# A change to a kernel

A Trainium2 kernel in raw Bass. Each change is traced through the code before it is run; then its result is given, and at the end why.

## The inputs

From the reference program:

~~~python
D_MODEL = 2048
BATCH = 1
SEQ = 512
DEPTH = 1
D_PLE = 256
RMS_EPS = 1e-6
POOL_WINDOWS = (2, 4, 8, 16)
N_POOL_GROUPS = 4
POOL_GROUP_DIM = 128
D_POOL = N_POOL_GROUPS * POOL_GROUP_DIM
N_HEADS = 12
QK_NOPE_DIM = 128
QK_ROPE_DIM = 64
QK_HEAD_DIM = QK_NOPE_DIM + QK_ROPE_DIM
V_HEAD_DIM = 128
Q_LORA_RANK = 512
KV_LORA_RANK = 512
D_ATTN = N_HEADS * V_HEAD_DIM
ROPE_THETA = 10000.0
Q_BLOCK = 128
D_MIX = D_POOL + D_ATTN
D_IN = D_POOL + Q_LORA_RANK + KV_LORA_RANK + QK_ROPE_DIM
PEER_HEADS = 8
PEER_N_KEYS = 128
PEER_N_EXPERTS = PEER_N_KEYS * PEER_N_KEYS
PEER_TOPK = 16
PEER_HALF_DIM = 128
PEER_QUERY_DIM = 2 * PEER_HALF_DIM
PEER_TOKEN_CHUNK = 128
PEER_V_SCALE = 0.5
kernel_name = "hymba_pool_mla_peer_block"
_drawn_inputs = setup_inputs
def setup_inputs(seed: int = 0) -> dict:
    key = jax.random.key(seed)
    ks = jax.random.split(key, 24)
    f32 = jnp.float32
    nrm = lambda k, shape, sc: jax.random.normal(k, shape, f32) * sc
    gain = lambda k, shape: 1.0 + 0.02 * jax.random.normal(k, shape, f32)
    L = DEPTH
    return {
        "x": jax.random.normal(ks[0], (BATCH, SEQ, D_MODEL), f32),
        "p": jax.random.normal(ks[1], (DEPTH, BATCH, SEQ, D_PLE), f32),
        "positions": jnp.broadcast_to(jnp.arange(SEQ, dtype=jnp.int32), (BATCH, SEQ)),
        "mix_norm_g": gain(ks[2], (L, D_MODEL)),
        "w_in": nrm(ks[3], (L, D_MODEL, D_IN), D_MODEL ** -0.5),
        "pool_w": nrm(ks[4], (L, N_POOL_GROUPS, POOL_GROUP_DIM, POOL_GROUP_DIM), POOL_GROUP_DIM ** -0.5),
        "pool_scale": gain(ks[5], (L, D_POOL)),
        "q_norm_g": gain(ks[6], (L, Q_LORA_RANK)),
        "w_uq": nrm(ks[7], (L, Q_LORA_RANK, N_HEADS * QK_HEAD_DIM), Q_LORA_RANK ** -0.5),
        "kv_norm_g": gain(ks[8], (L, KV_LORA_RANK)),
        "w_ukv": nrm(ks[9], (L, KV_LORA_RANK, N_HEADS * (QK_NOPE_DIM + V_HEAD_DIM)), KV_LORA_RANK ** -0.5),
        "w_o": nrm(ks[10], (L, D_MIX, D_MODEL), D_MIX ** -0.5),
        "ffn_norm_g": gain(ks[11], (L, D_MODEL)),
        "peer_wq": nrm(ks[12], (L, D_MODEL, PEER_HEADS * PEER_QUERY_DIM), D_MODEL ** -0.5),
        "peer_sub_keys": nrm(ks[13], (L, PEER_HEADS, 2, PEER_N_KEYS, PEER_HALF_DIM), PEER_HALF_DIM ** -0.5),
        "peer_u": nrm(ks[14], (L, PEER_N_EXPERTS, D_MODEL), D_MODEL ** -0.5),
        "peer_v": nrm(ks[15], (L, PEER_N_EXPERTS, D_MODEL), PEER_V_SCALE),
        "ple_norm_g": gain(ks[16], (L, D_MODEL)),
        "ple_w_gate": nrm(ks[17], (L, D_MODEL, D_MODEL), D_MODEL ** -0.5),
        "ple_w_proj": nrm(ks[18], (L, D_PLE, D_MODEL), D_PLE ** -0.5),
        "final_norm_g": gain(ks[19], (D_MODEL,)),
    }
def setup_inputs(seed=0):
    import zlib
    import numpy as np
    out = dict(_drawn_inputs(seed))
    spreads = {}
    factors = {'pool_scale': 18.488,
     'q_norm_g': 5.738,
     'kv_norm_g': 4.477,
     'ple_norm_g': 64.0,
     'final_norm_g': 8.472,
     'ffn_norm_g': 5.907}
    for name, (base, spread) in spreads.items():
        noise = np.random.default_rng([zlib.crc32(name.encode()), seed]).standard_normal(out[name].shape)
        drawn = base * np.exp(spread * noise) if base else spread * noise
        out[name] = __import__('jax').numpy.asarray(drawn.astype(out[name].dtype))
    for name, factor in factors.items():
        out[name] = (out[name] * factor).astype(out[name].dtype)
    return out
~~~

## The kernel

This version passes the check below. Parts that the changes do not touch are left out, as marked.

~~~python
from contextlib import ExitStack
import concourse.bass as bass
import numpy as np
from concourse import mybir
F32 = mybir.dt.float32
F32R = mybir.dt.float32r
BF16 = mybir.dt.bfloat16
U32 = mybir.dt.uint32
I32 = mybir.dt.int32
ALU = mybir.AluOpType
ACT = mybir.ActivationFunctionType
AX = mybir.AxisListType
P = 128
T = 512
D = 2048
DC = D // P
TC = T // P
# ... lines 18 to 23 left out
PH = 8
TOPK = 16
# ... lines 26 to 28 left out
HK = PH * TOPK
# ... lines 30 to 32 left out
TK = 42
# ... lines 34 to 46 left out
U_ALONE = U_WQ + 2 * PH + 2 * (PH - 1)
# ... lines 48 to 52 left out
U_PEER = U_WQ + 2 * PH + N_GROUPS
PER_GROUP = 7
N_PEER = PER_GROUP * N_GROUPS
U_PROJ = U_PEER + N_PEER
U_AHEAD = U_PEER + 1 + PER_GROUP
N_AHEAD = U_PROJ - U_AHEAD
U_GATE = U_PROJ + 2
C_IDENT, C_IOTA, C_MASK, C_DUP = 0, 128, 256, 384
C_GAIN = 512
G_MIX, G_FFN, G_PLE, G_FIN, G_Q, G_KV, G_POOL = (C_GAIN + o for o in (0, 16, 32, 48, 64, 68, 72))
N_GAIN = 76
TB = 32
N_TB = TW // TB
PUT_TB = P // TB
ONE_TB = N_TB - PUT_TB
OH = 8
# ... lines 69 to 76 stand in the diff
G_DOT = 15
KEPT_GROUPS = N_GROUPS - 1
KEPT = {1: 6, 3: 7}
def build_block(nc, x_t, p_t, positions, gains, consts, rope_cols, pool_inv, w_in, pool_w, w_head, w_v,
                w_o, w_q, keys, u_t, u_rows, v_t, v, w_proj, w_gate, out_t):
    ctx = ExitStack()
    with ctx:
        base = (nc.sbuf_base + 63) // 64 * 64
        h_dram = nc.dram_tensor("spilled_scores", (N_GROUPS, P, TW), F32, kind="Internal").ap()
        g_dram = nc.dram_tensor("gate_matrix", (N_TB, P, NK, TB), F32, kind="Internal").ap()
        def at(name, offset, shape, dtype=F32):
            return nc.alloc_sbuf_tensor_at(name, shape, dtype, offset=base + offset)
        K = 1024
# ... lines 90 to 93 left out
        h_at, one, two, rest = 40 * K, 72 * K, 136 * K, 200 * K
# ... lines 95 to 119 left out
        expert = at("expert", rest + 15 * K, [P, PH, TOPK], U32)
# ... lines 121 to 127 left out
        fold = at("fold", rest + 2 * K + 736, [P, TK])
        expert_c = at("expert_c", rest + 17 * K + 576, [P, PH, TOPK], U32)
# ... lines 130 to 151 left out
        key_p = at("key_p", two + 55 * K, [P, T])
        key_r = at("key_r", two + 57 * K, [P, T])
        pool_wt = at("pool_wt", two + 59 * K, [P, 4, P])
        dup = at("dup", two + 61 * K, [P, P])
        k_all = at("k_all", one, [P, 2 * PH, NK])
        q_f = [at(f"q_f{i}", one + (8 + 2 * i) * K, [P, T]) for i in range(2)]
        s_f = [at(f"s_f{i}", one + (12 + 2 * i) * K, [P, TC, NK]) for i in range(2)]
        s_cut = at("s_cut", one + 16 * K, [P, TC, NK])
        carrier = at("carrier", one + 54 * K, [P, 1])
        cand = at("cand", one + 18 * K, [P, TC, PAIRS_ALL])
# ... lines 162 to 168 stand in the diff
        sel = [at(f"sel{i}", one + (42 + 2 * i) * K, [P, TC, PH, TOPK]) for i in range(3)]
        pair_e = at("pair_e", one + 59 * K, [P, 2, TOPK])
        cell = at("cell", rest + 18 * K + 832, [P, PH, TOPK], U32)
        put_gate = at("put_gate", rest + 19 * K + 320, [P, PH, TOPK])
        t_v = [at(f"t_v{i}", one + 48 * K + 256 * i, [P, TC, TOPK]) for i in range(2)]
        t_i = [at(f"t_i{i}", one + 49 * K + 256 * i, [P, TC, TOPK], U32) for i in range(2)]
        b_v = at("b_v", one + 50 * K, [P, TC, TOPK])
        b_pos = at("b_pos", one + 50 * K + 256, [P, TC, TOPK], U32)
        pos_hl = at("pos_hl", one + 51 * K, [P, 2, TC * TOPK], U32)
        b_exp = at("b_exp", one + 52 * K, [P, TC, TOPK])
# ... lines 179 to 181 left out
        hk_ij = at("hk_ij", one, [P, N_OH, 2 * OH, RUN], BF16)
        hk_g = at("hk_g", one + 3584, [P, N_OH, 3 * OH, RUN], BF16)
        hk_gate = at("hk_gate", one + 8960, [P, N_OH * OH])
# ... lines 185 to 293 left out
        e_scaled, e_gelu, e_gated, e_hi, e_ready = (
            sem(f"e_{n}") for n in ("scaled", "gelu", "gated", "hi", "ready"))
# ... lines 296 to 302 left out
        row_in = [sem(f"row_in{i}") for i in range(4)]
        top_row_in = sem("top_row_in")
        row_done = sem("row_done")
        dots_gelu, mix_ready = sem("dots_gelu"), sem("mix_ready")
        acc_turned, acc_added = sem("acc_turned"), sem("acc_added")
        p_in = sem("p_in")
        p_hi, p_ready = sem("p_hi"), sem("p_ready")
        x3_hi_ready, x3_ready, h3_sq = (sem(f"x3_{n}") for n in ("hi", "ready", "sq"))
        proj_done, act_proj_out, dve_proj_out = sem("proj_done"), sem("act_proj_out"), sem("dve_proj_out")
        gate_pre, gate_sig, gate_mul, h_end = (sem(f"gate_{n}") for n in ("pre", "sig", "mul", "end"))
        end_sq = sem("end_sq")
# ... lines 314 to 320 stand in the diff
            return m if m or not par else GROUP
        def head_block(j):
            return j if j < HEAD_HALF else j - HEAD_HALF + 8
        def chunk(tensor, n):
            if isinstance(n, int):
                return tensor[:, n, :]
            return tensor[:, bass.ds(n, 1), :].rearrange("p a t -> p (a t)")
        def row_slot(k):
            return (k - TOP) % 2 if k < FRONT else (k - FRONT) % 4
        def row_loads(k):
            if k < FRONT:
                return (k - TOP) // 2 + 1
            return (k - FRONT) // 4 + 1 + (EARLY // 2 if row_slot(k) < 2 else 0)
# ... lines 334 to 389 left out
        def quarters_before(q):
            return (q + 1) * 4 * GATE_UNITS // N_OH
        def begun(i):
            return min(q for q in range(N_OH) if quarters_before(q) > 4 * i)
        def ended(i):
            return min(q for q in range(N_OH) if quarters_before(q) >= 4 * i + 4)
        block = ctx.enter_context(nc.Block())
        @block.sync
        def _(sp):
# ... lines 399 to 428 left out
            with sp.Fori(1, N_IN) as n:
# ... lines 430 to 446 left out
            with sp.Fori(0, DC) as n:
# ... lines 448 to 452 left out
            with sp.Fori(1, PH) as i:
# ... lines 454 to 456 left out
            def load_alone(e):
                load_unit(U_ALONE + e, packed(u_t, spilled(2 * (PH - 1) + e) if U_ALONE + e < U_PEER else U_ALONE + e - U_PEER))
            for e in range(PLAIN + 2):
                load_alone(e)
            def store_block(b, s):
                sp.wait_ge(g_out, min((TB // OH) * 2 * (b + 1), 2 * N_OH))
# ... lines 463 to 474 left out
            sp.wait_ge(gates_put, 16 * TOPK * PH)
# ... lines 476 to 492 left out
            def peer_group(g, par, first=False, last=False):
# ... lines 494 to 496 left out
                if not first and not last:
# ... lines 498 to 500 left out
                for q in range(4):
                    load_peer(g, 3 + q - (1 if last else 0), par, v_t, g * 4 + q, first=first)
                    if last and q == 1:
# ... lines 504 to 511 left out
            with sp.Fori(1, N_GROUPS // 2 - 1) as g2:
# ... lines 513 to 515 left out
            peer_group(N_GROUPS - 1, 1, last=True)
            for n in range(2):
                load_unit(U_PROJ + n, packed(w_proj, n))
            with sp.Fori(0, DC) as n:
# ... lines 520 to 526 left out
        def _(pe):
            def passes(out, blk, slot, m_hi, m_lo, first, last):
                pe.matmul(out, w_hi[slot][:, blk, :], m_hi, start=first, stop=False)
                pe.matmul(out, w_hi[slot][:, blk, :], m_lo, start=False, stop=False)
                return pe.matmul(out, w_lo[slot][:, blk, :], m_hi, start=False, stop=last)
# ... lines 532 to 577 left out
            with pe.Fori(0, 2) as i:
# ... lines 579 to 604 left out
            def turn_probs(hd, t):
# ... lines 606 to 608 left out
                elif t >= 2:
# ... lines 610 to 669 left out
            with pe.Fori(0, (HEADS - 2) // 2) as i:
# ... lines 671 to 684 left out
            with pe.Fori(1, DC // 2) as i:
# ... lines 686 to 727 left out
            with pe.Fori(2, PH) as hd:
                query_head(hd)
            def sparse_rows_b(i):
                pe.wait_ge(stage_b_ready, i + 1)
                if i < 2:
                    pe.wait_ge(g_out, 2 * N_OH)
# ... lines 734 to 738 left out
            def alone(e, quarter_done=None):
                spill(2 * (PH - 1) + e, e % 2, U_ALONE + e, (U_ALONE + e) % 2, quarter_done=quarter_done)
            def last_scores(quarter):
                if quarter == 1:
                    pe.wait_ge(s_ready, 2 * PH - 2)
                    key_scores(2 * PH - 1, 1)
# ... lines 745 to 747 left out
            pe.wait_ge(s_ready, 2 * PH - 1)
# ... lines 749 to 753 left out
            pe.wait_ge(topk_step, PER_TOPK * PH)
            pe.wait_ge(s_ready, 2 * PH)
# ... lines 756 to 777 left out
            def gate_unit(i):
                def quarter_done(quarter):
                    for q in range(N_OH):
# ... lines 781 to 783 left out
                if i < GATE_UNITS - 1:
                    spill(2 * (PH - 1) + e, e % 2, U_ALONE + e, (U_ALONE + e) % 2, quarter_done=quarter_done)
# ... lines 786 to 794 left out
            def fold_acc_b():
                for half in range(2):
                    pe.wait_ge(acc_added, 3 + half)
                    for c in range(DC // 2):
                        k = DC // 2 * half + c
                        mm = pe.matmul(bank[6 + half][:, c * TK:(c + 1) * TK], row_acc_b[:, k * P:(k + 1) * P],
                                       fold[:, :], start=True, stop=True)
# ... lines 802 to 808 left out
            def late_product(g, par, u, slot):
                half_in(u, 0)
                half_in(u, 1)
                for i, m in enumerate((0, 3, 1, 2)):
                    if i == 0:
                        pe.wait_ge(e_ready, GROUP * g + GROUP - 1)
                    elif i == 3:
# ... lines 816 to 823 left out
            def free_bank(g, q, c, keeping, first):
# ... lines 825 to 827 left out
                elif not first:
# ... lines 829 to 831 left out
            def second_product(g, par, q, u, slot, first=False, keeping=True, ends=False):
# ... lines 833 to 836 left out
                for c in range(4):
# ... lines 838 to 840 left out
                    elif not holds:
# ... lines 842 to 848 left out
            def peer_group(g, par, first=False, last=False, ends=False):
                keeping = not last
                for k, scaled in enumerate((g * GROUP, g * GROUP + 1, g * GROUP + 3)[:2 if last else 3]):
# ... lines 852 to 856 left out
                    if last:
# ... lines 858 to 862 left out
                for q in range(4):
                    k = 3 + q - (1 if last else 0)
                    u, slot = peer_unit(g, k), place(peer_unit(g, k), peer_slot(k, par))
                    if last and q == 0:
# ... lines 867 to 875 left out
            with pe.Fori(1, N_GROUPS // 2 - 1) as g2:
# ... lines 877 to 879 left out
            peer_group(N_GROUPS - 1, 1, last=True)
            pe.wait_ge(p_ready, 2)
            for n in range(DC):
                u, b = U_PROJ + n // 8, n % 8 * 2
# ... lines 884 to 887 left out
                elif 2 <= n < 6:
# ... lines 889 to 899 left out
            with pe.Fori(1, DC // 2 - 1) as i:
# ... lines 901 to 923 left out
        def _(act):
            def hi(u, slot, halves=(0, 1), n=8, ahead=0):
                slot = place(u, slot)
                for s in halves:
                    act.wait_ge(raw_loaded[s], 16 * u + (16 - 16 * ahead))
                    if s == 0 and not (isinstance(u, int) and u < 2):
                        act.wait_ge(weights_used, u - 1)
                    act.activation(w_hi[slot][:, 8 * s:8 * s + n, :], raw[s][:, 0:n, :], ACT.Copy)\
                       .then_inc(hi_ready, 1)
            def hi_peer(g, k, par, halves=(0, 1), first=False):
                u, slot = peer_unit(g, k), peer_slot(k, par)
                if first:
                    return hi(u, slot, halves)
# ... lines 937 to 951 left out
            for i in range(4):
                if i < 2:
                    hi(0, 0, halves=(i,))
                for c in range(4 * i, 4 * i + 4):
                    if c == 0:
                        act.wait_ge(x_first, 16)
                    elif c == 1 or c % 4 == 0:
# ... lines 959 to 961 left out
            hi(1, 1)
            for c in range(DC):
                if c == 8:
                    hi(2, 0)
                act.activation(sq_x[:, c, :], h[:, c, :], ACT.Square).then_inc(sq_ready, 1)
            hi(3, 1)
            hi(4, 0)
            std(0, rinv)
            hi(5, 1)
# ... lines 971 to 979 left out
            hi(6, 0)
# ... lines 981 to 983 left out
            with act.Fori(0, 2) as i:
                hi(2 * i + 7, 1)
                hi(2 * i + 8, 0)
            latent_sq(1)
            hi(11, 1)
            std(2, rinv_l)
            latent_hi(1)
            hi(12, 0)
            act.wait_ge(key_sum, 1)
            act.activation(key_r[:, :], bank[6][:, :], ACT.Copy).then_inc(key_ready, 1)
            hi(U_HEAD0, U_HEAD0 % 2, n=HEAD_HALF)
# ... lines 995 to 1016 left out
            def head(hd, slot, n=HEAD_HALF):
                u = hd + U_HEAD
                hi(u + 1, 1 - slot, n=n)
# ... lines 1020 to 1025 left out
            hi(U_V, U_V % 2)
            head_q(0)
            head_k(U_HEAD0)
            for n in range(1, N_V):
                hi(U_V + n, (U_V + n) % 2)
# ... lines 1031 to 1034 left out
            hi(U_HEAD + 1, (U_HEAD + 1) % 2, n=HEAD_HALF)
            head_exp(0)
            with act.Fori(0, (HEADS - 2) // 2) as i:
# ... lines 1038 to 1043 left out
            def residual_out(n, k):
                hi(n + U_WO + 1, (U_WO + 1 + k) % 2)
# ... lines 1046 to 1056 left out
            with act.Fori(1, DC // 2) as i:
# ... lines 1058 to 1074 left out
            hi(U_WQ + 1, (U_WQ + 1) % 2)
            std(3, rinv)
            hi(U_WQ + 2, U_WQ % 2)
# ... lines 1078 to 1089 left out
            def choice(i, turning=False):
                u = 4 * i + U_WQ - 2
                hi(u + 1, (U_WQ + 1) % 2)
# ... lines 1093 to 1097 left out
                hi(u + 2, U_WQ % 2)
# ... lines 1099 to 1104 left out
                hi(u + 3, (U_WQ + 1) % 2)
                score_out(2 * i, 0)
                hi(u + 4, U_WQ % 2)
# ... lines 1108 to 1113 left out
            with act.Fori(2, PH) as i:
                choice(i)
            score_out(2 * PH - 1, 1)
            for e in range(PLAIN):
                if e != PLAIN - 2:
                    hi(U_ALONE + e + 1, (U_ALONE + e + 1) % 2)
                if e == 3:
                    act.wait_ge(col_made, 1)
                    act.activation(rinv_col[:, :], bank[2][:, 0:4], ACT.Copy).then_inc(col_made, 1)
                    gates(PH - 1)
                spill(2 * (PH - 1) + e, e % 2, U_ALONE + e)
# ... lines 1125 to 1129 left out
                if e == 5:
                    def spread(i):
                        return bank[i][:, P:P + OH * N_OH].rearrange("p (q t) -> p q t", t=OH).unsqueeze(3)\
                            .to_broadcast([P, N_OH, OH, RUN])
                    act.wait_ge(hk_turned, 3)
                    act.activation(hk_gate[:, :], bank[2][:, P:P + OH * N_OH], ACT.Copy).then_inc(hk_ready, 1)
# ... lines 1136 to 1139 left out
                    act.wait_ge(topk_step, PER_TOPK * PH)
                    hi(U_ALONE + PLAIN - 1, (U_ALONE + PLAIN - 1) % 2, halves=(0,))
                    act.wait_ge(b_cleared, 2)
                    for q in range(SHARE):
                        if q == 2:
                            hi(U_ALONE + PLAIN - 1, (U_ALONE + PLAIN - 1) % 2, halves=(1,))
# ... lines 1146 to 1170 left out
            def hi_half(e, half):
                hi(U_ALONE + e, (U_ALONE + e) % 2, halves=(half,))
            def spill_alone(e):
                spill(2 * (PH - 1) + e, e % 2, U_ALONE + e)
            def g_free(b):
                if b == 0:
                    act.wait_ge(row_done, TOP)
# ... lines 1178 to 1192 left out
            for q in range(N_OH):
                gate_set(q)
            act.wait_ge(g_out, 2 * N_OH)
# ... lines 1196 to 1205 left out
                act.wait_ge(e_scaled, j + 1)
                act.activation(h_g[:, :, :], by_blocks(h_s), ACT.Gelu_apprx_tanh).then_inc(e_gelu, 1)
            def gated_hi(j, a):
                act.wait_ge(e_gated, j + 1)
                act.activation(by_blocks(a_hi[a]), h_a[:, :, :], ACT.Copy).then_inc(e_hi, 1)
            def activate(j, a):
                gelu(j)
                gated_hi(j, a)
            def third_hi(c):
                act.wait_ge(v_added, adds_before(N_GROUPS - 1) + c + 1)
# ... lines 1216 to 1221 stand in the diff
            def peer_group(g, par, first=False, last=False):
                p = g * GROUP + 1
                def between(k, j, a):
                    hi_peer(g, k, par, halves=(0,), first=first)
                    gelu(j)
                    hi_peer(g, k, par, halves=(1,), first=first)
                    gated_hi(j, a)
                if first:
                    act.wait_ge(row_done, FRONT)
                    hi_peer(g, 1, par, first=True)
                    act.wait_ge(g_stored[1], 16 * (ONE_TB // 2))
                    rows_stage_b(1)
                    act.wait_ge(g_done, 2 * N_OH)
# ... lines 1235 to 1244 left out
                if last:
                    activate(p + 2, a_slot(2, par))
                else:
                    between(3, p + 2, a_slot(2, par))
                    if first:
                        rows_evict_b(0)
                        rows_evict_b(1)
                        rows_stage_b(2)
                        rows_stage_b(3)
                    between(4, p + 3, a_slot(0, 1 - par))
                    if first:
                        rows_evict_b(2)
# ... lines 1257 to 1262 stand in the diff
                    elif q and not (first and q == 3):
                        hi_peer(g, 4 + q, par, first=first)
                    elif q:
                        hi_peer(1, 0, 1)
                    if last and q == 1:
# ... lines 1268 to 1278 stand in the diff
                peer_group(2 * g2, 0)
                peer_group(2 * g2 + 1, 1)
            peer_group(G_DOT - 1, 0)
            act.wait_ge(row_done, ALL_ROWS)
            act.activation(mix[:, :], dots[:, :], ACT.Gelu_apprx_tanh, scale=rinv_col[:, 0:1]).then_inc(dots_gelu, 1)
            act.activation(mix_b[:, :], dots_b[:, :], ACT.Gelu_apprx_tanh, scale=rinv_col[:, 2:3]).then_inc(dots_gelu, 1)
            peer_group(G_DOT, 1)
            with act.Fori(G_DOT // 2 + 1, N_GROUPS // 2 - 1) as g2:
                peer_group(2 * g2, 0)
# ... lines 1288 to 1298 stand in the diff
                if more:
                    hi(n + U_GATE + 1, (U_GATE + 1 + k) % 2, ahead=N_AHEAD)
                act.wait_ge(gate_pre, n + 1)
                act.activation(g_sig[:, :], g_pre[:, :], ACT.Sigmoid).then_inc(gate_sig, 1)
                if not more:
                    return
                alone()
                act.wait_ge(h_end, n + 1)
                act.activation(bank[2 + k][:, :], chunk(h, n), ACT.Square).then_inc(end_sq, 1)
            act.wait_ge(gate_pre, 1)
            act.activation(g_sig[:, :], g_pre[:, :], ACT.Sigmoid).then_inc(gate_sig, 1)
            act.wait_ge(h_end, 1)
            act.activation(bank[2][:, :], h[:, 0, :], ACT.Square).then_inc(end_sq, 1)
            with act.Fori(0, (DC - 2) // 2) as i:
# ... lines 1313 to 1318 left out
        def _(dve):
            def lo(u, slot, halves=(0, 1), n=8):
                slot = place(u, slot)
                for s in halves:
                    dve.wait_ge(hi_ready, 2 * u + s + 1)
                    dve.tensor_tensor(w_lo[slot][:, 8 * s:8 * s + n, :], raw[s][:, 0:n, :],
                                      w_hi[slot][:, 8 * s:8 * s + n, :].bitcast(F32), ALU.subtract)\
                       .then_inc(lo_ready, 1)
# ... lines 1327 to 1336 left out
            def inverse(k, buf, n):
                dve.wait_ge(stat_sum, k + 1)
                dve.tensor_scalar(buf[:, :], bank[7][:, :], 1.0 / n, EPS, ALU.mult, ALU.add).then_inc(stat_var, 1)
# ... lines 1340 to 1354 left out
            dve.tensor_reduce(fold[:, :], ident[:, 0:SHARE * TK].rearrange("p (q t) -> p t q", t=TK), AX.X, ALU.add)\
# ... lines 1356 to 1358 left out
            def add_squares(i):
                dve.wait_ge(sq_ready, 4 * i + 4)
                dve.tensor_reduce(x_acc[i][:, :], sq_x[:, 4 * i:4 * i + 4, :].rearrange("p c t -> p t c"), AX.X, ALU.add)\
# ... lines 1362 to 1371 left out
            for i in range(1, 4):
                dve.wait_ge(x_added, 3 + i)
                dve.tensor_tensor(x_acc[0][:, :], x_acc[0][:, :], x_acc[i][:, :], ALU.add).then_inc(x_added, 1)
# ... lines 1375 to 1392 left out
            rope_do(dve.tensor_scalar(turn[:, :], ang[:, :], 1 / two_pi, magic, ALU.mult, ALU.add))
            rope_do(dve.tensor_scalar(turn[:, :], turn[:, :], -magic, None, ALU.add))
            for c in (c1, c2, c3):
                rope_do(dve.scalar_tensor_tensor(ang[:, :], turn[:, :], -c, ang[:, :], ALU.mult, ALU.add))
            rope_do(dve.tensor_scalar(ang[:, :], ang[:, :], rope_c[:, 1:2], None, ALU.add))
            rope_do(dve.tensor_scalar(turn[:, :], ang[:, :], float(np.float32(np.pi)), -two_pi, ALU.is_gt, ALU.mult))
            rope_do(dve.tensor_tensor(ang[:, :], ang[:, :], turn[:, :], ALU.add))
# ... lines 1400 to 1416 left out
            with dve.Fori(0, 2) as i:
# ... lines 1418 to 1483 left out
            with dve.Fori(0, (HEADS - 2) // 2) as i:
# ... lines 1485 to 1492 left out
            def acc_add(a, n, b, squares):
                dve.wait_ge(squares, n + 1)
                dve.wait_ge(acc_step, ACC * a + n + 1)
                dve.tensor_tensor(acc[:, :], acc[:, :], bank[b][:, :], ALU.add).then_inc(acc_step, 1)
            acc_clear()
            dve.wait_ge(x_again, 64)
            with dve.Fori(0, DC // 2) as i:
                for k in range(2):
# ... lines 1501 to 1503 left out
                    dve.tensor_tensor(chunk(h, n), bank[k][:, :], chunk(h, n), ALU.add).then_inc(h_ready, 1)
# ... lines 1505 to 1513 left out
            def step_by_step(done):
                k = [0]
                def step(ins, max_next=False):
                    k[0] += 1
                    ins.then_inc(topk_step, 1)
                    if max_next:
                        before_max(topk_step, done + k[0])
                    else:
                        dve.wait_ge(topk_step, done + k[0])
                return step, k
# ... lines 1524 to 1527 left out
            def top16(step, values, index, src, cut, n, mid=lambda: None, late=lambda: None):
                for t in range(TC):
                    ins = dve.max(values[:, t, 0:8], src[:, t, 0:n])
                step(ins, max_next=True)
# ... lines 1532 to 1534 left out
                step(ins, max_next=True)
# ... lines 1536 to 1538 left out
                step(ins, max_next=True)
# ... lines 1540 to 1542 left out
                step(ins)
            def half_topk(step, n, p, late=lambda: None):
                before_max(s_ready, n + 1)
                top16(step, t_v[p], t_i[p], s_f[p], s_cut, NK, late=late)
                step(dve.tensor_copy(t_if[p][:, :, :], t_i[p][:, :, :]))
            def best_pairs(step, **more):
                runs = [P, TC, FULL, TOPK]
                dve.tensor_tensor(cand[:, :, FULL * TOPK:PAIRS_ALL], t_v[0][:, :, FULL:TOPK],
                                  t_v[1][:, :, 0:1].to_broadcast([P, TC, TOPK - FULL]), ALU.add)
                step(dve.tensor_tensor(cand[:, :, 0:FULL * TOPK].rearrange("p t (a b) -> p t a b", b=TOPK),
                                       t_v[0][:, :, 0:FULL].unsqueeze(3).to_broadcast(runs),
                                       t_v[1][:, :, :].unsqueeze(2).to_broadcast(runs), ALU.add),
                     max_next=True)
                top16(step, b_v, b_pos, cand, cand_cut, PAIRS_ALL, **more)
            def keys_and_gates(step, hd, between=lambda: None):
# ... lines 1558 to 1561 left out
                step(dve.tensor_scalar(pos_hl[:, 1, :], flat, 15, None, ALU.bitwise_and))
                step(dve.scalar_tensor_tensor(low_over[:, :], flat, float(FULL * TOPK), pos_hl[:, 1, :], ALU.is_ge, ALU.mult))
                def in_runs(tile):
                    return tile.unsqueeze(2).to_broadcast([P, TC * TOPK, RUN])
                dve.tensor_tensor(pos_b[:, 0, :, :], in_runs(pos_hl[:, 0, :]), in_runs(low_over[:, :]), ALU.add)
                step(dve.tensor_tensor(pos_b[:, 1, :, :], in_runs(pos_hl[:, 1, :]), in_runs(low_over[:, :]), ALU.subtract))
                runs = [P, TC * TOPK, TOPK // RUN, RUN]
                for p in range(2):
                    dve.tensor_tensor(pick[p][:, :, :].rearrange("p k (a r) -> p k a r", r=RUN),
                                      pos_b[:, p, :, :].unsqueeze(2).to_broadcast(runs),
                                      ranks[:, None, :].to_broadcast([P, TC * TOPK, TOPK])
                                      .rearrange("p k (a r) -> p k a r", r=RUN), ALU.is_equal)\
                       .then_inc(pick_ready, 1)
                dve.wait_ge(pick_ready, 2 * hd + 2)
                for p in range(2):
                    ins = dve.tensor_tensor(
                        picked[p][:, :, :].rearrange("p (t k) m -> p t k m", t=TC),
# ... lines 1579 to 1584 stand in the diff
                def chosen(i):
                    if isinstance(hd, int):
                        return sel[i][:, :, hd, :]
                    return sel[i][:, :, bass.ds(hd, 1), :].rearrange("p t a k -> p t (a k)")
                def of_head(tensor):
                    if isinstance(hd, int):
                        return tensor[:, hd, :]
# ... lines 1592 to 1598 stand in the diff
                                       ALU.mult))
                i_of, j_of = chosen(0), chosen(1)
                dve.scalar_tensor_tensor(of_head(expert), i_of[:, TCD, :], float(NK), j_of[:, TCD, :], ALU.mult, ALU.add)
                dve.scalar_tensor_tensor(of_head(expert_c), i_of[:, TCD - 1, :], float(NK), j_of[:, TCD - 1, :],
                                         ALU.mult, ALU.add)
                dve.scalar_tensor_tensor(pair_e[:, 0, :], j_of[:, 0, :], float(NK * TB),
                                         rope_c[:, 2:3].to_broadcast([P, TOPK]), ALU.mult, ALU.add)
                step(dve.tensor_scalar(pair_e[:, 1, :], i_of[:, 0, :], float(TB), None, ALU.mult))
                step(dve.tensor_tensor(of_head(cell), pair_e[:, 0, :], pair_e[:, 1, :], ALU.add))
            lo(U_WQ + 1, (U_WQ + 1) % 2)
# ... lines 1609 to 1620 left out
            def top_dot(k):
                if isinstance(k, int) and k == 0:
                    dve.wait_ge(rows_out, 4)
                dve.wait_ge(top_row_in, 16 * k + 16)
                dve.scalar_tensor_tensor(top_row[:, :], top_row[:, :], 1.0, x_rows[:, :], ALU.mult, ALU.mult,
                                         accum_out=column(dots, k)).then_inc(row_done, 1)
            def choose_head(i):
                u = 4 * i + U_WQ - 2
                step, k = step_by_step(PER_TOPK * (i - 1))
                half_topk(step, 2 * i - 2, 0, late=lo_half(u + 2, even, 0))
                lo(u + 2, even, halves=(1,))
                query_out(2 * i, 0, u)
                half_topk(step, 2 * i - 1, 1)
                lo(u + 3, odd)
                best_pairs(step, mid=lo_half(u + 4, even, 0), late=lo_half(u + 4, even, 1))
                query_out(2 * i + 1, 1, u + 2)
                if not isinstance(i, int):
                    top_dot(i - 2)
                keys_and_gates(step, i - 1, between=lo_half(u + 5, odd, 0))
                lo(u + 5, odd, halves=(1,))
# ... lines 1641 to 1647 stand in the diff
            lo(U_ALONE + 2, even, halves=(1,))
# ... lines 1649 to 1655 stand in the diff
            dve.tensor_copy(gate_rows[:, :], sel[2][:, TCD, :, :].rearrange("p h k -> p (h k)"))
            def row_dot(k, b, loads, part_b=False):
                dve.wait_ge(row_in[b], 16 * loads)
                got = early_row[b] if isinstance(k, int) and k < FRONT and not part_b else row[b]
                dve.scalar_tensor_tensor(got[:, :], got[:, :], 1.0, (x_rows_b if part_b else x_rows)[:, :],
                                         ALU.mult, ALU.mult,
                                         accum_out=column(dots_b if part_b else dots, k)).then_inc(row_done, 1)
            def row_mix(k, b, loads, before, part_b=False):
                to = row_acc_b if part_b else row_acc
                dve.wait_ge(row_in[b], 16 * loads)
# ... lines 1666 to 1670 left out
                dve.scalar_tensor_tensor(to[:, :], row[b][:, :], column(mix_b if part_b else mix, k), to[:, :],
                                         ALU.mult, ALU.add).then_inc(row_done, 1)
            def early_dot(e):
                k = TOP + e
# ... lines 1675 to 1678 left out
            def split_gates():
# ... lines 1680 to 1683 left out
                for part in range(2):
                    dve.tensor_tensor(gates_left, gates_left, first_of(part), ALU.subtract).then_inc(hk_split, 1)
                    dve.wait_ge(hk_split, 2 * part + 1)
                    dve.tensor_copy(hk_g[:, :, OH * (part + 1):OH * (part + 2), :],
                                    gates_left.unsqueeze(3).to_broadcast([P, N_OH, OH, RUN])).then_inc(hk_split, 1)
                    dve.wait_ge(hk_split, 2 * part + 2)
            def one_hots(q, s):
# ... lines 1691 to 1697 left out
                for part in range(3):
                    ins = dve.tensor_tensor(one_g[s][:, OH * part:OH * (part + 1), :, :], one_ij[s][:, 0:OH, :, :],
# ... lines 1700 to 1705 left out
                lo(U_ALONE + e, (U_ALONE + e) % 2, halves=(half,))
            lo(U_ALONE + 7, (U_ALONE + 7) % 2, halves=(0,))
            one_hots(0, 0)
            lo(U_ALONE + 7, (U_ALONE + 7) % 2, halves=(1,))
            lo(U_ALONE + 8, U_ALONE % 2, halves=(0,))
            early_dot(2)
            lo(U_ALONE + 8, U_ALONE % 2, halves=(1,))
            one_hots(1, 1)
            for q in range(N_OH):
                for i in range(GATE_UNITS):
# ... lines 1716 to 1722 stand in the diff
                    one_hots(q + 2, q % 2)
            def scale(j, m, par, n, u=None, b=None):
                if m == GROUP - 1:
                    dve.wait_ge(h_in[par], 16 * n + 16)
                    dve.tensor_tensor(by_quarters(h_s), h_pre[par][:, :, :], by_quarters(rinv), ALU.mult)\
                       .then_inc(e_scaled, 1)
                    return
                dve.wait_ge(weights_used, u + 1)
                dve.tensor_tensor(h_s[:, :], bank[b][:, 0:TW], rinv[:, 0:TW], ALU.mult).then_inc(e_scaled, 1)
            def gate(j, m, par, n):
# ... lines 1733 to 1742 left out
            def add_acc(i):
                dve.wait_ge(acc_turned, i + 1)
                hc = h[:, 4 * i:4 * i + 4, T - P:T]
                dve.tensor_tensor(hc, bank[6 + i % 2][:, :].rearrange("p (c k) -> p c k", k=P), hc, ALU.add)\
                   .then_inc(acc_added, 1)
            def add_acc_b():
                for half in range(2):
                    dve.wait_ge(acc_turned, 5 + half)
                    hc = h[:, DC // 2 * half:DC // 2 * (half + 1), TD:TD + TK]
                    dve.tensor_tensor(hc, bank[6 + half][:, 0:DC // 2 * TK].rearrange("p (c k) -> p c k", k=TK), hc, ALU.add)\
                       .then_inc(acc_added, 1)
            def peer_group(g, g2, par, first=False, last=False, rows=lambda position: None):
                ends = g == KEPT_GROUPS - 1
                p = g * GROUP + 1
                def lo_half(k, s):
                    if last and k == 6:
                        lo(U_PROJ, U_PROJ % 2, halves=(s,))
                    elif first and k == 7:
# ... lines 1761 to 1770 left out
                if first:
                    lo_half(1, 0)
                    lo_half(1, 1)
                    dve.wait_ge(g_done, 2 * N_OH)
# ... lines 1775 to 1792 left out
                if last:
# ... lines 1794 to 1801 left out
                if last:
                    add_acc(2)
                    add_acc(3)
                keeping = not last
                def add_v(q, c):
# ... lines 1807 to 1810 left out
                    else:
                        dve.wait_ge(weights_used, peer_unit(g, 3 + q - (1 if last else 0)) + 1)
                    hc = h[:, 4 * q + c, 0:TD]
                    out = bank[KEPT[q] if keeping and kept(q, c) else 2 + c]
                    dve.tensor_tensor(hc, out[:, 0:TD], hc, ALU.add).then_inc(v_added, 1)
                for q in range(4):
                    k = 4 + q - (1 if last else 0)
                    chained = q == 0 and not last
# ... lines 1819 to 1823 left out
                    if last and q == 1:
                        add_acc_b()
                    if last and q == 2:
# ... lines 1827 to 1835 left out
                            dve.wait_ge(g_first, 16)
                            dve.wait_ge(g_stored[0], 16 * ((ONE_TB + 1) // 2))
                        gated_lo(p + 3, 0, 1 - par)
                    elif q == 2:
                        rows(9)
                    elif q == 1:
                        rows(7)
                    elif q == 3:
                        rows(11)
                    add_v(q, 2)
                    add_v(q, 3)
# ... lines 1847 to 1852 stand in the diff
                    dve.tensor_tensor(pt_lo[:, c, :], pt[:, c, :], pt_hi[:, c, :].bitcast(F32), ALU.subtract)\
                       .then_inc(p_ready, 1)
            def third_lo(c):
                dve.wait_ge(x3_hi_ready, c + 1)
# ... lines 1857 to 1862 stand in the diff
            def in_group(g, op_a, op_b):
                def row_at(position):
                    if position not in row_positions(g):
                        return
                    n = row_positions(g).index(position)
                    if n in a_places(g):
                        op_a(a_places(g).index(n))
                    else:
                        op_b(b_places(g).index(n))
                return row_at
# ... lines 1873 to 1897 left out
                peer_group(g, g // 2, g % 2, rows=dots_of(g))
            for g in range(G_DOT, N_GROUPS - 1):
                peer_group(g, g // 2, g % 2, rows=mixes_of(g))
            acc_clear()
            peer_group(N_GROUPS - 1, N_GROUPS // 2 - 1, 1, last=True)
            def proj_out(n):
                if n % 8 == 7:
                    dve.wait_ge(weights_used, U_PROJ + n // 8 + 1)
                else:
                    dve.wait_ge(proj_done, n + 1 - n // 8)
# ... lines 1908 to 1921 stand in the diff
            def gate_out(n, k, more=True):
                if more:
                    lo(n + U_GATE + 1, (U_GATE + 1 + k) % 2)
                dve.wait_ge(weights_used, n + U_GATE + 1)
                dve.tensor_tensor(g_pre[:, :], bank[k][:, :], rinv[:, :], ALU.mult).then_inc(gate_pre, 1)
                dve.wait_ge(gate_sig, n + 1)
                dve.tensor_tensor(g_mul[:, :], g_sig[:, :], chunk(proj, n), ALU.mult).then_inc(gate_mul, 1)
                dve.wait_ge(gate_mul, n + 1)
                dve.tensor_tensor(chunk(h, n), chunk(h, n), g_mul[:, :], ALU.add).then_inc(h_end, 1)
                if not isinstance(n, int) or n < DC - 1:
                    acc_add(2, n, 2 + k, end_sq)
            gate_out(0, 0, more=False)
            with dve.Fori(0, (DC - 2) // 2) as i:
# ... lines 1935 to 1937 left out
            dve.tensor_scalar(neg_max[:, :], bank[6][:, 0:2 * TC:2], 1.0 / D, EPS, ALU.mult, ALU.add)
# ... lines 1939 to 1942 left out
            dve.scalar_tensor_tensor(row_sum[:, :], bank[7][:, 0:2 * TC:2], 1.0 / D, neg_max[:, :], ALU.mult, ALU.add)\
# ... lines 1944 to 1955 left out
        def _(pool):
# ... lines 1957 to 1962 left out
            for g, w in enumerate(WINDOWS):
# ... lines 1964 to 1967 left out
                for e in range(g + 1):
                    s = 2 ** e
                    win_do(pool.tensor_tensor(win[i][:, s:T], src[:, s:T], src[:, 0:T - s], ALU.add))
# ... lines 1971 to 1981 left out
            with pool.Fori(1, HEADS // 2) as i:
# ... lines 1983 to 1985 left out
            def put_gate_of(hd, k):
                if k == 0:
                    pool.wait_ge(topk_step, PER_TOPK * (hd + 1))
                    if hd:
                        pool.wait_ge(gates_put, 16 * TOPK * hd)
                pool.indirect_dma_start(g_dram.rearrange("b j i t -> (b j i t)").unsqueeze(1),
                                        bass.IndirectOffsetOnAxis(ap=cell[:, hd, k:k + 1], axis=0),
                                        put_gate[:, hd, k:k + 1], None, compute_op=ALU.add)\
                    .then_inc(gates_put, 16)
            def load_row(n, index=None, table=None):
                b = row_slot(n)
                into = (early_row if n < FRONT else row)[b]
                if n < FRONT:
                    before = n - 2 if n >= TOP + 2 else -1
                elif n < FRONT + 4:
# ... lines 2001 to 2015 left out
                        k = first_b(g) + b_places(g).index(n)
                        index = expert_b[:, k:k + 1]
                    load_row(first_place(g) + n, index, table)
            pool.wait_ge(zeros_stored, 16 * 2 * PUT_TB)
            def load_top(k):
                if k:
                    pool.wait_ge(row_done, k)
                pool.indirect_dma_start(top_row[:, :], None, u_rows,
                                        bass.IndirectOffsetOnAxis(ap=expert[:, k // TOPK, k % TOPK:k % TOPK + 1], axis=0))\
                    .then_inc(top_row_in, 16)
# ... lines 2026 to 2032 stand in the diff
                        pool.wait_ge(weights_used, U_SPARE)
                        load_row(TOP)
                    if hd == PH - 2 and k == TOPK // 2 + 2:
                        load_row(TOP + 1)
            for k in range(2, EARLY):
                for j in range(2):
                    put_gate_of(PH - 1, 2 * k - 4 + j)
                load_row(TOP + k)
            for k in range(2 * EARLY - 4, TOPK):
                put_gate_of(PH - 1, k)
            pool.wait_ge(row_done, FRONT)
            pool.wait_ge(g_done, 2 * N_OH)
# ... lines 2045 to 2071 left out
def kernel(x, p, positions, mix_norm_g, w_in, pool_w, pool_scale, q_norm_g, w_uq, kv_norm_g, w_ukv, w_o,
# ... lines 2073 to 2082 left out
    arrays = {
# ... lines 2084 to 2097 left out
        "keys": a(peer_sub_keys)[0].reshape(2 * PH, NK, P).transpose(2, 0, 1),
# ... lines 2099 to 2113 left out
~~~

## The check

Each version is built for the chip and then run in the instruction-level simulator with its race detector on. The run must end, and the outputs must be finite and agree with the reference within bounds. A version can fail by a data race, a semaphore race, a deadlock, NaN or inf, wrong values, a read of memory that it has not written, or a refusal by the build. The simulator fills memory that was never written with NaN and refuses most reads of bytes that still belong to an earlier tile. The race detector takes semaphore waits and drains, with what follows from them, as order. Queue order serves between TensorE's matmuls and transposes, except in the row-tile case below; on another engine it does not order a compute instruction's write after an earlier compute instruction's read, whatever the distance. It also counts as data races, when nothing orders them, two engines on one PSUM bank and 32-partition quadrant, reads included; two matmuls from different row tiles of one tiling mode into one bank and quadrant; and two Pool instructions in which different Q7 cores both read or both write the same 16 partitions, the cores being counted from each operand's start partition. A wait on an engine's compute instruction covers its earlier compute instructions. Most reads of SBUF or PSUM bytes last written under another tensor's name are refused, padding included.

## Change 1, to the kernel above

~~~diff
--- before.py
+++ after.py
@@ -69,8 +69,8 @@
 N_OH = -(-(TD - P) // OH)
 RUN = 4
 ROWS = HK
-TOP = 7
-EARLY = 8
+TOP = 5
+EARLY = 10
 FRONT = TOP + EARLY
 ROWS_B = -(-HK // SHARE)
 ALL_ROWS = ROWS + ROWS_B
@@ -162,7 +162,8 @@
         cand_cut = at("cand_cut", one + 18 * K + 2304, [P, TC, PAIRS_ALL])
         low_over = at("low_over", one + 51 * K + 512, [P, TC * TOPK], U32)
         pick = [at(f"pick{i}", one + (23 + 2 * i) * K, [P, TC * TOPK, TOPK], BF16) for i in range(2)]
-        picked = [at(f"picked{i}", one + (27 + 2 * i) * K, [P, TC * TOPK, TOPK], BF16) for i in range(2)]
+        picked_both = at("picked_both", one + 27 * K, [P, 2 * TC * TOPK, TOPK], BF16)
+        picked = [picked_both[:, TC * TOPK * i:TC * TOPK * (i + 1), :] for i in range(2)]
         pos_b = at("pos_b", one + 31 * K, [P, 2, TC * TOPK, RUN], BF16)
         ranks = at("ranks", one + 32 * K, [P, TOPK], BF16)
         top_row = at("top_row", one + 33 * K, [P, D])
@@ -314,7 +315,7 @@
         col_var, col_std, col_inv, diag_ready = (sem(n) for n in ("col_var", "col_std", "col_inv", "diag_ready"))
         fin_ready = sem("fin_ready")
         out_stored = sem("out_stored")
-        PER_TOPK = 24
+        PER_TOPK = 25
         ROPE_STEPS = 11
         ACC = DC + 1
         def a_slot(m, par):
@@ -1216,6 +1217,7 @@
                 act.wait_ge(acc_added, 6)
                 act.activation(x2_hi[:, c, :], h[:, c, :], ACT.Copy,
                                scale=gain[:, G_PLE - C_GAIN + c:G_PLE - C_GAIN + c + 1]).then_inc(x3_hi_ready, 1)
+            def third_sq(c):
                 if c >= 2:
                     act.wait_ge(acc_step, ACC + c)
                 act.activation(sq_h[c % 2][:, :], h[:, c, :], ACT.Square).then_inc(h3_sq, 1)
@@ -1257,6 +1259,8 @@
                         rows_evict_b(3)
                 for q in range(4):
                     if last and q == 3:
+                        for c in range(4, 8):
+                            third_hi(c)
                         hi(U_PROJ, U_PROJ % 2, ahead=N_AHEAD)
                     elif last:
                         hi_peer(g, 3 + q, par)
@@ -1268,11 +1272,10 @@
                         act.wait_ge(p_in, 16)
                         for c in range(2):
                             act.activation(pt_hi[:, c, :], pt[:, c, :], ACT.Copy).then_inc(p_hi, 1)
-                    if last and q:
-                        for c in range(2 * q - 2, 2 * q if q < 3 else DC):
+                    if last and 0 < q < 3:
+                        for c in range(2 * q - 2, 2 * q):
                             third_hi(c)
-                            if c == 9:
-                                hi(U_PROJ + 1, (U_PROJ + 1) % 2, ahead=N_AHEAD)
+                            third_sq(c)
             peer_group(0, 0, first=True)
             peer_group(1, 1)
             with act.Fori(1, G_DOT // 2) as g2:
@@ -1288,11 +1291,22 @@
                 peer_group(2 * g2 + 1, 1)
             peer_group(N_GROUPS - 2, 0)
             peer_group(N_GROUPS - 1, 1, last=True)
+            third_hi(8)
+            third_hi(9)
+            hi(U_PROJ + 1, (U_PROJ + 1) % 2, ahead=N_AHEAD)
             for n in range(0, DC, 2):
                 if n == 8:
                     hi(U_GATE, U_GATE % 2, ahead=N_AHEAD)
                 act.wait_ge(proj_done, n + 1 - n // 8)
                 act.activation(proj[:, n, :], bank[n % 8][:, :], ACT.Copy).then_inc(act_proj_out, 1)
+                if n < 6:
+                    third_hi(n + 10)
+                    third_hi(n + 11)
+                elif n >= 8:
+                    third_sq(n - 4)
+                    third_sq(n - 3)
+            for c in range(12, DC):
+                third_sq(c)
             hi(U_GATE + 1, (U_GATE + 1) % 2, ahead=N_AHEAD)
             std(4, rinv)
             def gate_out(n, k, more=True):
@@ -1579,6 +1593,11 @@
                         pick[p][:, :, :].rearrange("p (t k) m -> p t k m", t=TC),
                         t_if[p][:, :, :].unsqueeze(2).to_broadcast([P, TC, TOPK, TOPK]), ALU.mult)
                 step(ins)
+                def fold(n):
+                    return dve.tensor_tensor(picked_both[:, :, 0:n], picked_both[:, :, 0:n], picked_both[:, :, n:2 * n],
+                                             ALU.add)
+                step(fold(TOPK // 2))
+                fold(TOPK // 4)
                 dve.wait_ge(gate_exp, hd + 1)
                 step(dve.tensor_reduce(b_sum[:, :], b_exp[:, :, :], AX.X, ALU.add))
                 step(dve.reciprocal(b_inv[:, :], b_sum[:, :]))
@@ -1592,7 +1611,7 @@
                     return tensor[:, bass.ds(hd, 1), :].rearrange("p a k -> p (a k)")
                 between()
                 for p in range(2):
-                    dve.tensor_reduce(chosen(p), picked[p][:, :, :].rearrange("p (t k) m -> p t k m", t=TC),
+                    dve.tensor_reduce(chosen(p), picked[p][:, :, 0:TOPK // 4].rearrange("p (t k) m -> p t k m", t=TC),
                                       AX.X, ALU.add)
                 dve.tensor_tensor(of_head(put_gate), b_exp[:, 0, :], b_inv[:, 0:1].to_broadcast([P, TOPK]), ALU.mult)
                 step(dve.tensor_tensor(chosen(2), b_exp[:, :, :], b_inv[:, :].unsqueeze(2).to_broadcast([P, TC, TOPK]),
@@ -1641,7 +1660,9 @@
                 assert k[0] == PER_TOPK
             choose_head(1)
             dve.wait_ge(rows_out, 4)
-            with dve.Fori(2, PH) as i:
+            with dve.Fori(2, TOP + 2) as i:
+                choose_head(i)
+            for i in range(TOP + 2, PH):
                 choose_head(i)
             step, k = step_by_step(PER_TOPK * (PH - 1))
             half_topk(step, 2 * PH - 2, 0, late=lo_half(U_ALONE + 2, even, 0))
@@ -1649,7 +1670,6 @@
             half_topk(step, 2 * PH - 1, 1)
             lo(U_ALONE + 3, odd)
             best_pairs(step, mid=lo_half(U_ALONE + 4, even, 0), late=lo_half(U_ALONE + 4, even, 1))
-            top_dot(TOP - 1)
             keys_and_gates(step, PH - 1, between=lo_half(U_ALONE + 5, odd, 0))
             assert k[0] == PER_TOPK
             lo(U_ALONE + 5, odd, halves=(1,))
@@ -1716,7 +1736,7 @@
                     for half in range(2):
                         if min(begun(i) + 1 + half, N_OH - 1) == q:
                             lo_half_of(PLAIN + i + 1, half)
-                for k, at_set in ((3, 1), (4, 7), (5, 15), (6, N_OH - 2), (7, N_OH - 1)):
+                for k, at_set in ((3, 1), (4, 5), (5, 9), (6, 13), (7, 17), (8, N_OH - 2), (9, N_OH - 1)):
                     if at_set == q:
                         early_dot(k)
                 if q + 2 < N_OH:
@@ -1847,6 +1867,8 @@
                     if last and q:
                         for c in range(2 * q - 2, 2 * q):
                             third_lo(c)
+                            if c < 4:
+                                third_sum(c)
             def pt_low():
                 for c in range(2):
                     dve.wait_ge(p_hi, c + 1)
@@ -1857,6 +1879,7 @@
                 dve.scalar_tensor_tensor(x2_lo[:, c, :], h[:, c, :],
                                          gain[:, G_PLE - C_GAIN + c:G_PLE - C_GAIN + c + 1],
                                          x2_hi[:, c, :].bitcast(F32), ALU.mult, ALU.subtract).then_inc(x3_ready, 1)
+            def third_sum(c):
                 dve.wait_ge(h3_sq, c + 1)
                 dve.wait_ge(acc_step, ACC + c + 1)
                 dve.tensor_tensor(acc[:, :], acc[:, :], sq_h[c % 2][:, :], ALU.add).then_inc(acc_step, 1)
@@ -1908,14 +1931,18 @@
                 dve.tensor_copy(proj[:, n, :], bank[n % 8][:, :]).then_inc(dve_proj_out, 1)
             for c in range(6, DC):
                 third_lo(c)
+                if c == 9:
+                    lo(U_PROJ + 1, (U_PROJ + 1) % 2)
                 if c in (9, 11, 13):
                     proj_out(c - 8)
-                if c == 9:
-                    lo(U_PROJ + 1, (U_PROJ + 1) % 2)
             proj_out(7)
             lo(U_GATE, U_GATE % 2)
             for n in range(9, DC, 2):
                 proj_out(n)
+                third_sum(n - 5)
+                third_sum(n - 4)
+            for c in range(12, DC):
+                third_sum(c)
             lo(U_GATE + 1, (U_GATE + 1) % 2)
             inverse(4, rinv, D)
             acc_clear()
@@ -2026,7 +2053,7 @@
             for hd in range(PH - 1):
                 for k in range(TOPK):
                     put_gate_of(hd, k)
-                    if k == 0:
+                    if k == 0 and hd < TOP:
                         load_top(hd)
                     if hd == PH - 2 and k == TOPK // 2:
                         pool.wait_ge(rows_out, 4)
~~~

### Trace

1. The hunks, in order.
- `TOP` 7→5, `EARLY` 8→10; `FRONT` stays 15. Touches `row_slot`, `row_loads`, `row_done`, `top_row_in`, `early_row`.
- `picked_both` replaces the two `picked` tensors at `one + 27 * K`.
- `PER_TOPK` 24→25: targets on `topk_step`.
- ACT `third_hi` is split; `third_sq` takes the Square into `sq_h[c % 2]`.
- ACT last group, q == 3: `third_hi(4..7)` before `hi(U_PROJ)`.
- ACT last group, q = 1, 2: `third_hi` and `third_sq` for c 0..3.
- ACT after the groups: `third_hi(8..15)`, `hi(U_PROJ + 1)`, `third_sq(4..15)` among the `proj` copies.
- DVE: two in-place `fold` adds on `picked_both`, one stepped.
- DVE: the reduce reads columns 0:4 of `picked[p]`.
- DVE head loop: `Fori(2, 7)`, then a static `choose_head(7)`.
- `top_dot(TOP - 1)` removed.
- `early_dot` schedule for k 3..9.
- DVE `third_lo` split; `third_sum` holds the add into `acc`; calls reordered around `proj_out`.
- Pool: `load_top(hd)` only for `hd < TOP`.

2. `picked_both`. 2·64·16 bf16 is 4096 bytes, from 27 K to 31 K, where `pos_b` begins. The two multiplies write rows 0:64 and 64:128, all 16 columns, under the new name, and `step(ins)` precedes the first fold, so every byte read is written. Operands are SBUF bf16 on VectorE from partition 0. The inner `fold` is local to `keys_and_gates` and leaves the tile `fold` alone.

3. Values and step count. Each row of `pick` has one 1, so a row of `picked` has at most one non-zero entry. `fold(8)` adds columns 8:16 onto 0:8, `fold(4)` adds 4:8 onto 0:4, and the reduce over 0:4 returns that entry exactly. One `step` is added, matching 24→25 and the assert.

4. Is `fold(TOPK // 4)` ordered without a step? It reads what `fold(8)` wrote, and `step(fold(TOPK // 2))` waits for that. Its own output is read by `dve.tensor_reduce(chosen(p), ...)`. Between them stands `step(dve.tensor_reduce(b_sum...))`, a wait on a later DVE instruction, which covers earlier ones. The next head's multiplies come after further steps, so the write after read is closed too.

5. Top rows. Before: `Fori(2, 8)` gave `top_dot(0..5)`, plus `top_dot(6)`. After: i = 2..6 gives `top_dot(0..4)`; i = 7 is an int, so `if not isinstance(i, int)` skips it. Pool runs `load_top(0..4)`; `load_top(4)` waits `row_done >= 4`, and `top_dot(4)` waits `top_row_in >= 80`, five loads of 16. `row_done` ends at 5 = TOP. `top_dot(4)` sits in i = 6; `load_top(4)` follows `put_gate_of(4, 0)`, needing `topk_step >= 125`, reached at the end of i = 5. No cycle.

6. Early rows. k = 5..14: `row_slot` gives 0, 1, 0, …; `row_loads(5)` = 1, `row_loads(14)` = 5. With EARLY = 10 each of slots 0 and 1 takes five loads, equal to `EARLY // 2`. `load_row(n)` waits on `before = n - 2` for n ≥ 7. Rows 5..14 read `expert` of head 0 only (14 < 16). `early_dot(2)` and 3..9 are printed; 0 and 1 lie in omitted lines. N_OH depends on TD, which is not printed; the passing table has `at_set` 15 ahead of `N_OH - 2`. If TD = T − P − TK = 342, N_OH = 27 and the sets 1, 5, 9, 13, 17, 25, 26 ascend; the definition is omitted.

7. Pool tail. `for k in range(2, EARLY)`: k = 2 puts 0, 1; k = 9 puts 14, 15; `range(16, 16)` is empty. All 16 puts of head 7 issue, giving `gates_put` = 16·16·8. Put 14, 15 come after `load_row(13)` (k = 8), which needs the dot of row 11, `early_dot(6)`, at set 13. Before, the last puts came after `load_row(14)`, needing the dot of row 12, `early_dot(5)` at set 15. The puts therefore finish on an earlier set than before, so SP's `gates_put` wait gains no later dependency. `load_row(14)` needs `early_dot(7)` at set 17, ahead of its consumer at the last set.

8. ACT's `act.wait_ge(row_done, TOP)` in `g_free(0)` now waits for 5, the end of the use of `top_row`. The `top_row` area is freed earlier; `top_dot(4)` is still the last reader. The removed `top_dot(TOP - 1)` carried only `top_row_in` and one `row_done` increment, both accounted for in step 5.

9. Order of the third-norm counters. ACT `third_hi`: 0, 1, 2, 3, 4..7, 8, 9, then n = 0, 2, 4 give 10..15. `third_sq`: 0..3, n = 8 gives 4, 5, n = 14 gives 10, 11, then 12..15. DVE `third_lo`: 0..5 in the group, 6..15 after. `third_sum`: 0..3, n = 9 gives 4, 5, n = 15 gives 10, 11, then 12..15. All ascend, 16 each. `third_sq(c)` waits `acc_step >= ACC + c`; `third_sum(c - 2)` waits for ACC + c − 1 and raises it to ACC + c, so `sq_h[c % 2]` is free.

10. Did `third_sq` lose the waits on `h`? It follows `third_hi(c)` on ACT's stream, whose `v_added` and `acc_added` waits precede it. `h` is next written by `gate_out`, after `third_sum(15)` waited on `h3_sq >= 16`. Closed by that wait.

11. Cycle in the last group? ACT at q = 3 needs `v_added` for c 4..7, that is DVE `add_v(1, ·)`, before `hi(U_PROJ)`. DVE: k = 3 + q, so `lo_half(6)` = `lo(U_PROJ)` falls at q = 3, after `add_v(1, ·)`. `third_lo(4), (5)` at q = 3 find `third_hi(4), (5)` already issued. `third_hi(8), (9)` need `add_v(2, ·)`, done before DVE's q = 3.

12. Cycle in the projection? ACT: `hi(U_PROJ + 1)`, wait `proj_done >= 1`, copy, `third_hi(10), (11)`. DVE: `third_lo(6..9)`, `lo(U_PROJ + 1)`, `proj_out(1)`, `third_lo(10)`. PE's n = 0 needs unit U_PROJ and `p_ready`; its bank waits for n 2..5 are omitted, and the banks 2..5 are the ones `add_v(3, ·)` reads, all ahead on DVE. `third_lo(12)` needs ACT past n = 2, `third_lo(14)` past n = 4; neither needs a later DVE instruction. `proj_out(7)` needs PE through n = 7. ACT n = 8 does `hi(U_GATE)`, needing `weights_used >= U_GATE - 1`, unit U_PROJ done; DVE `lo(U_GATE)` follows. ACT n = 10: `third_sq(6)` needs `third_sum(4)`, after `proj_out(9)`. DVE `third_sum(6)` after `proj_out(11)` needs ACT past n = 10. The chain advances to n = 15. The `hi` and `lo` calls keep their unit order, so `hi_ready` and `lo_ready` counts hold.

13. Aliasing. `x2_hi` writes for 10..15 and `sq_h` writes now overlap the `proj` copies; their addresses are omitted. DVE's `proj_out(1)` already ran between `third_lo(9)` and `third_lo(10)`, so `proj` and `x2` were live together. PE's wait before summing `acc` is omitted; `acc_step` keeps its totals.

14. Weighing. No fault follows from the printed lines. The riskiest new access is the unstepped `fold(TOPK // 4)`, closed by `step(dve.tensor_reduce(b_sum...))`. Residual risk lies in omitted lines: a builder precision check on bf16 adds, the early-dot schedule, and PE's position of the `acc` sum. The version is expected to pass.

Verdict before the run: it passes the check (chance of passing: 77 in 100).

### Result

The version passed the check. It also gave the right result on a Trainium2 chip.

## Why change 1 passed

A near version read memory that it had not written, or went out of bounds:

~~~text
RuntimeError: Attempt to read data for sbuf tensor picked_both_134 (id: 91) accessed memory that's potentially conflicting with
  - picked0_132 (line 88, 
~~~

From that version to this one:

~~~diff
--- before.py
+++ after.py
@@ -163,6 +163,6 @@
         low_over = at("low_over", one + 51 * K + 512, [P, TC * TOPK], U32)
         pick = [at(f"pick{i}", one + (23 + 2 * i) * K, [P, TC * TOPK, TOPK], BF16) for i in range(2)]
-        picked = [at(f"picked{i}", one + (27 + 2 * i) * K, [P, TC * TOPK, TOPK], BF16) for i in range(2)]
         picked_both = at("picked_both", one + 27 * K, [P, 2 * TC * TOPK, TOPK], BF16)
+        picked = [picked_both[:, TC * TOPK * i:TC * TOPK * (i + 1), :] for i in range(2)]
         pos_b = at("pos_b", one + 31 * K, [P, 2, TC * TOPK, RUN], BF16)
         ranks = at("ranks", one + 32 * K, [P, TOPK], BF16)
~~~

The change could most easily have broken at the new reads of `picked_both` in `fold`. The line `picked = [picked_both[:, TC * TOPK * i:TC * TOPK * (i + 1), :] for i in range(2)]` makes both halves views of one tensor. The two multiplies therefore write rows 0:64 and 64:128, all 16 columns and 4096 bytes, under the name that `fold(TOPK // 2)` reads.

The near version allocated `picked0` and `picked1` as separate tensors at `one + (27 + 2 * i) * K`, over the same bytes as `picked_both`. Before the first fold no printed line writes under the name `picked_both`, and the message reports a read of `picked_both_134` conflicting with `picked0_132`. The reader is likely `fold(TOPK // 2)`; the message names no instruction. The rule comes from the check and the message: most reads of bytes last written under another tensor's name are refused. The addresses coincide, so the near version would likely compute the same values on a chip (not run).

Ordering also holds. `step(ins)` precedes the first fold, and `step(fold(TOPK // 2))` precedes the second. The unstepped `fold(TOPK // 4)` is covered by the wait in `step(dve.tensor_reduce(b_sum...))`, since a wait on a compute instruction covers the engine's earlier compute instructions. `top_dot(0..4)` matches `load_top` for `hd < TOP`.

The trace in hindsight. Step 2 decided it by checking that the multiplies write the bytes "under the new name"; step 14 ranked `fold(TOPK // 4)` above that place. Step 10 is false in "`h` is next written by `gate_out`" for c 0..3: `add_v` writes chunks 12..15 of `h` after `third_sq(0..3)`; per chunk the claim holds. Steps 6 and 7 rested on a guessed TD and on omitted waits in `load_row`; steps 11 to 13 rested on omitted lines for `lo_half`, PE's bank waits and addresses. The result settles the doubts of step 14: the bf16 adds build, and the early-dot schedule and the `acc` sum raise no fault.

To carry over. When a change adds one wide tensor over the bytes of several existing ones, check that the writers go through slices of the new tensor before its first read, since the check refuses most reads of bytes last written under another name.
